# A change to a kernel

A Trainium2 kernel in Tile. Each change is traced through the code before it is run; then its result is given, and at the end why.

## The inputs

From the reference program:

~~~python
D_MODEL = 1024
BATCH = 1
SEQ = 2048
DEPTH = 2
GRID_W = 64
CTX_LEN = 256
EPS = 1e-6
N_DIR = 2
CONV_K = 3
SSD_HEADS = 6
SSD_HEAD_DIM = 64
SSD_GROUPS = 2
SSD_HPG = SSD_HEADS // SSD_GROUPS
SSD_STATE = 64
SSD_CHUNK = 128
SSD_WIDTH = SSD_HEADS * SSD_HEAD_DIM
GDN_HEADS = 4
GDN_HEAD_DIM = 64
GDN_CHUNK = 64
GDN_WIDTH = GDN_HEADS * GDN_HEAD_DIM
ATTN_Q_HEADS = 6
ATTN_KV_HEADS = 2
ATTN_GROUP = ATTN_Q_HEADS // ATTN_KV_HEADS
ATTN_HEAD_DIM = 64
ATTN_WIDTH = ATTN_Q_HEADS * ATTN_HEAD_DIM
ATTN_KV_WIDTH = ATTN_KV_HEADS * ATTN_HEAD_DIM
ATTN_BLOCK = 128
ROPE_THETA = 10000.0
D_MIX = SSD_WIDTH + GDN_WIDTH + ATTN_WIDTH
CONV_SPLITS = (SSD_WIDTH, SSD_GROUPS * SSD_STATE, SSD_GROUPS * SSD_STATE, GDN_WIDTH, GDN_WIDTH, GDN_WIDTH)
CONV_DIM = sum(CONV_SPLITS)
PROJ_SPLITS = (CONV_DIM, SSD_WIDTH, N_DIR * SSD_HEADS, GDN_WIDTH, N_DIR * GDN_HEADS, N_DIR * GDN_HEADS,
               ATTN_WIDTH, ATTN_KV_WIDTH, ATTN_KV_WIDTH, ATTN_WIDTH)
def setup_inputs(seed: int = 0) -> dict:
    key = jax.random.key(seed)
    ks = jax.random.split(key, 24)
    f32 = jnp.float32
    def nrm(k, shape, s):
        return jax.random.normal(k, shape, f32) * s
    def dt_bias_init(k, shape):
        dt = jnp.exp(jax.random.uniform(k, shape, f32, math.log(1e-3), math.log(1e-1)))
        return dt + jnp.log(-jnp.expm1(-dt))
    return {
        'x': nrm(ks[0], (BATCH, SEQ, D_MODEL), 1.0),
        'c': nrm(ks[1], (BATCH, D_MODEL), 1.0),
        'ctx': nrm(ks[2], (BATCH, CTX_LEN, D_MODEL), 1.0),
        'c_ctx': nrm(ks[3], (D_MODEL,), 1.0),
        'norm_w': 1.0 + nrm(ks[4], (DEPTH, D_MODEL), 0.02),
        'w_mod': nrm(ks[5], (DEPTH, D_MODEL, 3 * D_MODEL), D_MODEL ** -0.5),
        'b_mod': nrm(ks[6], (DEPTH, 3 * D_MODEL), 0.01),
        'w_in': nrm(ks[7], (DEPTH, D_MODEL, PROJ_DIM), D_MODEL ** -0.5),
        'conv_w': nrm(ks[8], (DEPTH, CONV_K, CONV_DIM), CONV_K ** -0.5),
        'conv_b': nrm(ks[9], (DEPTH, CONV_DIM), 0.01),
        'ssd_A_log': jnp.log(jax.random.uniform(ks[10], (DEPTH, N_DIR, SSD_HEADS), f32, 1.0, 16.0)),
        'ssd_dt_bias': dt_bias_init(ks[11], (DEPTH, N_DIR, SSD_HEADS)),
        'ssd_D': 1.0 + nrm(ks[12], (DEPTH, SSD_HEADS), 0.1),
        'ssd_norm_w': 1.0 + nrm(ks[13], (DEPTH, SSD_WIDTH), 0.02),
        'gdn_A_log': jnp.log(jax.random.uniform(ks[14], (DEPTH, N_DIR, GDN_HEADS), f32, 1.0, 16.0)),
        'gdn_dt_bias': dt_bias_init(ks[15], (DEPTH, N_DIR, GDN_HEADS)),
        'gdn_norm_w': 1.0 + nrm(ks[16], (DEPTH, GDN_HEAD_DIM), 0.02),
        'q_norm_w': 1.0 + nrm(ks[17], (DEPTH, ATTN_HEAD_DIM), 0.02),
        'k_norm_w': 1.0 + nrm(ks[18], (DEPTH, ATTN_HEAD_DIM), 0.02),
        'w_out': nrm(ks[19], (DEPTH, D_MIX, D_MODEL), D_MIX ** -0.5),
    }
def setup_inputs(seed=0):
    import zlib
    import numpy as np
    out = dict(_drawn_inputs(seed))
    spreads = {}
    factors = {'ctx': 3.143,
     'norm_w': 3.513,
     'b_mod': 3.564,
     'conv_b': 8.0,
     'ssd_D': 22.448,
     'ssd_norm_w': 14.906,
     'gdn_norm_w': 8.0,
     'q_norm_w': 8.0,
     'k_norm_w': 8.0}
    for name, (base, spread) in spreads.items():
        noise = np.random.default_rng([zlib.crc32(name.encode()), seed]).standard_normal(out[name].shape)
        drawn = base * np.exp(spread * noise) if base else spread * noise
        out[name] = jnp.asarray(drawn.astype(out[name].dtype))
    for name, factor in factors.items():
        out[name] = (out[name] * factor).astype(out[name].dtype)
    return out
~~~

## The kernel

This version passes the check below. Parts that the changes do not touch are left out, as marked.

~~~python
from contextlib import ExitStack
import numpy as np
import concourse.bass as bass
import concourse.tile as tile
from concourse import mybir
from concourse._compat import with_exitstack
F32 = mybir.dt.float32
F32R = mybir.dt.float32r
AF = mybir.ActivationFunctionType
ALU = mybir.AluOpType
AX = mybir.AxisListType
PSUM = bass.MemoryType.PSUM
DRAM = bass.MemoryType.DRAM
P = 128
D = 1024
KD = D // P
LC, LX = 256, 2048
NTOK = LC + LX
NT = NTOK // P
TC = LC // P
DEPTH = 2
# ... lines 22 to 28 left out
HS, HG, HQ, HK = 6, 4, 6, 2
GRP = [(0, 6), (6, 6), (12, 6)]
GT = 768
def rev(t):
    return TC - 1 - t if t < TC else NT + TC - 1 - t
def _consts():
    k = np.arange(P)
    kk, ii = k[:, None], k[None, :]
    same = (kk // 64) == (ii // 64)
    loc = np.arange(64)[None, :]
    kl = kk % 64
    parts = dict(
        ident=np.eye(P),
# ... lines 42 to 44 left out
        ones=np.ones((P, P)),
# ... lines 46 to 54 left out
    return off, np.concatenate(arrs, axis=1)
# ... lines 56 to 68 left out
def hybrid_kernel(ctx, tc, x, c, ctx_in, c_ctx, norm_w, w_mod, b_mod, w_in, conv_w, conv_b, ssd_A_log,
# ... lines 70 to 72 left out
    const = ctx.enter_context(tc.tile_pool(reuse_waits="tile", name="const", bufs=1))
    lay = ctx.enter_context(tc.tile_pool(reuse_waits="tile", name="lay", bufs=2))
    dram = ctx.enter_context(tc.tile_pool(name="dram", bufs=1, space=DRAM))
# ... lines 76 to 79 left out
    def cc(n):
        o, w = C_OFF[n]
        return cst[:, o:o + w]
    ident = cc("ident")
    identr = const.tile([P, P], F32R, name="identr")
# ... lines 85 to 90 left out
    with tc.tile_pool(reuse_waits="tile", name="ini", bufs=1) as ini:
# ... lines 92 to 102 left out
    qt_d = dram.tile([P, HQ, NTOK], F32, name="qt_d")
# ... lines 104 to 112 left out
    sm_d = dram.tile([HQ * NTOK], F32, name="sm_d")
    xn_d = dram.tile([NT, P, 384], F32, name="xn_d")
    mx_d = dram.tile([D, NTOK], F32, name="mx_d")
# ... lines 116 to 132 left out
    def layer_vectors(l, L, ps=None):
        lv = L[0]
        with ExitStack() as vx:
            vp = vx.enter_context(tc.tile_pool(reuse_waits="tile", name="vec", bufs=1))
            if ps is None:
                pool = vx.enter_context(tc.tile_pool(reuse_waits="tile", name="vps0", bufs=1, space=PSUM, side="right"))
                ps = lambda name: pool.tile([P, 512], F32, name=name)
# ... lines 140 to 147 left out
            pt = ps("ptv")
# ... lines 149 to 154 left out
        for o, n, src in ((0, 12, ssd_dt_bias[l].rearrange("a b -> (a b)")),
                          (12, 8, gdn_dt_bias[l].rearrange("a b -> (a b)")),
                          (20, 12, ssd_A_log[l].rearrange("a b -> (a b)")),
                          (32, 8, gdn_A_log[l].rearrange("a b -> (a b)")), (40, 6, ssd_D[l])):
            nc.sync.dma_start(rowv[:, o:o + n], src[None, :].to_broadcast([P, n]))
        for a, src in enumerate((q_norm_w, k_norm_w)):
            nc.sync.dma_start(qkw[:, a, :], src[l:l + 1, :].to_broadcast([P, 64]))
    def modulation(l, L, ps=None, parts=(0, 1), hook=None, wmp=None):
        lv, mod, rowv, qkw = L
        last = l == DEPTH - 1
        wm = w_mod[l].rearrange("(p k) n -> p k n", k=KD)
        early = ps is None
        with ExitStack() as vx:
            if ps is None:
                pool = vx.enter_context(tc.tile_pool(reuse_waits="tile", name="vps1", bufs=1, space=PSUM, side="right"))
                ps = lambda name: pool.tile([P, 512], F32, name=name, bufs=2 if name == "pmv" else 1)
            if early:
                wmp = vx.enter_context(tc.tile_pool(reuse_waits="tile", name="wm", bufs=6, side="right"))
            for nb in (0, 2, 1, 3, 4, 5):
# ... lines 174 to 176 left out
                pm = ps("pmv")[0:4, :]
                kn = 2
                for kh in range(KD // kn):
                    if hook and nb == 0 and kh == 3:
                        hook()
                    ks = slice(kn * kh, kn * kh + kn)
# ... lines 183 to 187 left out
                    eng = nc.gpsimd if kh % 2 == 1 else nc.vector
# ... lines 189 to 194 left out
                nc.vector.tensor_copy(mr, pm)
                two = cc("two")[0:4, :]
                if nb < 4:
                    pt = ps("pmt")[:, 0:8]
                    for j in range(4):
                        nc.tensor.matmul(pt[:, 2 * j:2 * j + 2], mr[:, j * P:(j + 1) * P], two, start=True, stop=True)
                    mt = mod[nb % 2][:, 4 * (nb // 2):4 * (nb // 2) + 4, :]
                    nc.vector.tensor_tensor(out=mt, in0=pt.rearrange("p (j c) -> p j c", c=2),
                                            in1=lv[:, 4 * nb:4 * nb + 4, None].to_broadcast([P, 4, 2]), op=ALU.add)
                    if nb >= 2:
                        nc.vector.scalar_tensor_tensor(out=mt, in0=mt, scalar=1.0,
                                                       in1=lv[:, 16 + 4 * nb:20 + 4 * nb, None].to_broadcast([P, 4, 2]), op0=ALU.add, op1=ALU.mult)
                else:
                    pt = ps("pmt")[0:2, :]
                    nc.tensor.matmul(pt, two, mr, start=True, stop=True)
                    bg = wmp.tile([2, 512], F32, name="bg", bufs=1)
                    nc.sync.dma_start(bg, b_mod[l:l + 1, ns].to_broadcast([2, 512]))
                    nc.vector.tensor_tensor(out=bg, in0=pt, in1=bg, op=ALU.add)
                    nc.sync.dma_start(gt_d[l, :, (nb - 4) * 512:(nb - 3) * 512], bg)
                yield
    for l in range(DEPTH):
        last = l == DEPTH - 1
        if l == 0:
            L = layer_tiles()
            def first():
                constants()
                layer_vectors(0, L)
            for _ in modulation(0, L, parts=(0,), hook=first):
                pass
            layer_rows(0, L)
        lv, mod, rowv, qkw = L
        kvx = ExitStack()
# ... lines 227 to 233 stand in the diff
            npool = ax.enter_context(tc.tile_pool(reuse_waits="tile", name="np", bufs=2))
            hp = ax.enter_context(tc.tile_pool(reuse_waits="tile", name="hp", bufs=1))
            wtp = ax.enter_context(tc.tile_pool(reuse_waits="tile", name="wtp", bufs=2))
            wp = ax.enter_context(tc.tile_pool(reuse_waits="tile", name="wp", bufs=2))
            cp = ax.enter_context(tc.tile_pool(reuse_waits="tile", name="cp", bufs=2))
            ptr = ax.enter_context(tc.tile_pool(reuse_waits="tile", name="ptr", bufs=3, space=PSUM))
            pmm = ax.enter_context(tc.tile_pool(reuse_waits="tile", name="pmm", bufs=5, space=PSUM))
            halo = hp.tile([P, NM, 2], F32, name="halo")
# ... lines 242 to 248 left out
            def qk_tile(t, ps, h0, nh):
                W = nh * 64
                sq = npool.tile([P, 5, 64], F32, name="qsq", tag="qsq", bufs=1)
                nc.scalar.activation(out=sq[:, :nh, :].rearrange("p h d -> p (h d)"), in_=ps[:, :W], func=AF.Square)
                ss = npool.tile([P, 2, 5], F32, name="qss")
                nc.vector.tensor_reduce(ss[:, 0, :nh], sq[:, :nh, :], axis=AX.X, op=ALU.add)
                nc.vector.tensor_scalar(out=ss[:, 0, :nh], in0=ss[:, 0, :nh], scalar1=1.0 / 64, scalar2=EPS,
                                        op0=ALU.mult, op1=ALU.add)
                rsqrt(ss[:, 1, :nh], ss[:, 0, :nh], nh)
                xq = npool.tile([P, 5, 64], F32, name="xq")
                nc.vector.tensor_tensor(out=xq[:, :nh, :], in0=ps[:, :W].rearrange("p (h d) -> p h d", d=64),
                                        in1=ss[:, 1, :nh, None].to_broadcast([P, nh, 64]), op=ALU.mult)
                nq = min(nh, HQ - h0)
                for a, (b, e) in enumerate(((0, nq), (nq, nh))):
                    if e > b:
                        nc.gpsimd.tensor_tensor(out=xq[:, b:e, :], in0=xq[:, b:e, :], in1=qkw[:, a:a + 1, :].to_broadcast([P, e - b, 64]), op=ALU.mult)
                if t >= TC:
                    rp = npool.tile([P, 2, 64], F32, name="rp")
                    nc.scalar.dma_start(rp, rope_in[(t - TC) * P:(t - TC + 1) * P, :].rearrange("p (a d) -> p a d", a=2))
# ... lines 268 to 284 left out
                    nc.vector.tensor_copy(hl[:, 3:5, 1, 0:1], cc("ones")[:, 0:2, None])
                qo = npool.tile([P, 5, P], F32R, name="qo", bufs=1)
                ts = slice(t * P, (t + 1) * P)
                for a, b in ((0, 3), (3, 5)):
                    pt = ptr.tile([P, 4, P], F32R, name="ptq", tag="pt")
# ... lines 290 to 301 left out
            def prep(t0, tb):
                j = 1 if t0 + tb < TC else 0
                xs = []
                for u in range(2):
# ... lines 306 to 311 left out
                    nc.vector.tensor_scalar(out=ss[:, 0:1], in0=ss[:, 0:1], scalar1=1.0 / D, scalar2=EPS,
                                            op0=ALU.mult, op1=ALU.add)
                    rsqrt(ss[:, 1:2], ss[:, 0:1], 1)
                    nc.vector.tensor_scalar(out=xt, in0=xt, scalar1=ss[:, 1:2], scalar2=None, op0=ALU.mult)
                    xs.append(xt)
                sl = slice(tb * P, tb * P + 256)
                for k2 in range(KD // 2):
                    pt = ptr.tile([P, 2, 256], F32, name="pt")
                    for kq in range(2):
                        k = 2 * k2 + kq
                        for u in range(2):
                            nc.tensor.transpose(pt[:, kq, u * P:(u + 1) * P], xs[u][:, k * P:(k + 1) * P], ident)
                    ht = xp.tile([P, 2, 256], F32, name="ht")
                    for kq in range(2):
                        k = 2 * k2 + kq
                        nc.scalar.activation(out=ht[:, kq, :], in_=pt[:, kq, :], func=AF.Identity,
                                             bias=mod[k // 4][:, k % 4, j:j + 1], scale=mod[k // 4][:, 4 + k % 4, j:j + 1])
                    ks = slice(2 * k2, 2 * k2 + 2)
                    nc.vector.tensor_copy(hi[:, ks, sl], ht)
                    nc.vector.tensor_tensor(out=lo[:, ks, sl], in0=ht, in1=hi[:, ks, sl].bitcast(F32), op=ALU.subtract)
            def load_w(c0, w):
                wh = wp.tile([P, KD, w], F32R, name="wh", tag="wh")
                wl = wp.tile([P, KD, w], F32R, name="wl", tag="wl")
                for kh in range(2):
                    ks = slice(4 * kh, 4 * kh + 4)
                    wt = wtp.tile([P, 4, w], F32, name="wt", tag="wt")
                    nc.sync.dma_start(wt, w_l[:, ks, c0:c0 + w])
                    nc.scalar.copy(out=wh[:, ks, :], in_=wt)
                    nc.vector.tensor_tensor(out=wl[:, ks, :], in0=wt, in1=wh[:, ks, :].bitcast(F32), op=ALU.subtract)
                return wh, wl
            with (tc.high_priority() if l else ExitStack()):
                prep(0, 0)
            w_first = load_w(*blocks[0][1:3])
            prep(0, 2)
# ... lines 346 to 353 stand in the diff
                            t = t0 + u
                            if bi == len(blocks) - 1 and g < 2 and u in (2, 4):
                                prep(GRP[g + 1][0], u - 2)
                            if last and t < TC and arg in (0, 2):
                                continue
                            ps = pmm.tile([P, w], F32, name="ps", tag="ps")
                            n = 0
                            for k in range(KD):
                                a = slice(u * P, (u + 1) * P)
                                for hh, ww in ((hi, wh), (hi, wl), (lo, wh)):
                                    nc.tensor.matmul(ps, hh[:, k, a], ww[:, k, :], start=(n == 0), stop=(n == 3 * KD - 1))
                                    n += 1
                            if arg < 2:
                                zw = 334 if arg == 0 else 50
                                zn = cp.tile([P, 334], F32, name="zn", tag="zn")
                                if arg == 0:
                                    nc.scalar.activation(out=zn, in_=ps, func=AF.Tanh, scale=0.5)
                                    nc.vector.scalar_tensor_tensor(out=zn, in0=zn, scalar=1.0, in1=ps, op0=ALU.add, op1=ALU.mult)
                                    nc.sync.dma_start(zn_d[t, :, 0:334], zn)
                                else:
                                    nc.vector.tensor_copy(gates[:, t, 0:6], ps[:, 50:56])
                                    nc.vector.tensor_copy(gates[:, rev(t), 6:12], ps[:, 56:62])
                                    nc.vector.tensor_copy(gates[:, t, 12:16], ps[:, 318:322])
                                    nc.vector.tensor_copy(gates[:, rev(t), 16:20], ps[:, 322:326])
                                    nc.vector.tensor_copy(gates[:, t, 20:28], ps[:, 326:334])
                                    if last and t < TC:
                                        continue
                                    for o0, s0, n0 in ((0, 0, 50), (50, 62, 256)):
                                        nc.scalar.activation(out=zn[:, o0:o0 + n0], in_=ps[:, s0:s0 + n0], func=AF.Tanh, scale=0.5)
                                        nc.vector.scalar_tensor_tensor(out=zn[:, o0:o0 + n0], in0=zn[:, o0:o0 + n0], scalar=1.0,
                                                                       in1=ps[:, s0:s0 + n0], op0=ALU.add, op1=ALU.mult)
                                    nc.sync.dma_start(zn_d[t, :, 334:640], zn[:, 0:306])
                            else:
# ... lines 387 to 394 stand in the diff
                    else:
                        for m in range(w // P):
                            ch = c0 // P + m
                            if kind == "t":
                                W = GT + 3
                                raw = cp.tile([P, W], F32, name="raw")
                                o = 2
                                if g == 0:
# ... lines 403 to 408 left out
                            for sb, (s0, sn) in enumerate(((0, 256), (256, 512)) if g == 0 else ((0, 384), (384, 384))):
                                if last and g == 0 and sb == 0 and (kind == "z" or ch in (4, 5, 6)):
# ... lines 411 to 413 left out
                                ps = pmm.tile([P, sn], F32, name="ps", tag="ps")
                                n = 0
                                for k in range(KD):
                                    for ww, hh in ((wh, hi), (wh, lo), (wl, hi)):
                                        nc.tensor.matmul(ps, ww[:, k, m * P:(m + 1) * P], hh[:, k, s0:s0 + sn],
                                                         start=(n == 0), stop=(n == 3 * KD - 1))
                                        n += 1
                                if kind == "z":
                                    z = cp.tile([P, 512], F32, name="z", tag="z", bufs=1)
                                    nc.scalar.activation(out=z[:, :sn], in_=ps, func=AF.Tanh, scale=0.5)
                                    nc.vector.scalar_tensor_tensor(out=z[:, :sn], in0=z[:, :sn], scalar=1.0, in1=ps,
                                                                   op0=ALU.add, op1=ALU.mult)
                                    nc.sync.dma_start(zt_d[(arg + m) * P:(arg + m + 1) * P,
                                                           t0 * P + s0:t0 * P + s0 + sn], z[:, :sn])
                                else:
                                    d0 = s0 + 2 if g else s0 + 1 + sb
                                    nc.scalar.copy(out=raw[:, d0:d0 + sn], in_=ps)
                            if kind == "t":
                                nc.gpsimd.tensor_copy(halo[:, ch, :], raw[:, 768:770])
                                n0 = GT if g < 2 else GT + 1
                                acc = cp.tile([P, GT + 1], F32, name="acc", tag="acc", bufs=1)
                                th = cp.tile([P, GT + 1], F32, name="th", bufs=1)
                                nc.vector.tensor_scalar(out=acc[:, :n0], in0=raw[:, 1:1 + n0], scalar1=lv[:, 43 + ch:44 + ch],
                                                        scalar2=lv[:, 65 + ch:66 + ch], op0=ALU.mult, op1=ALU.add)
                                nc.vector.scalar_tensor_tensor(out=acc[:, :n0], in0=raw[:, 0:n0], scalar=lv[:, 32 + ch:33 + ch],
                                                               in1=acc[:, :n0], op0=ALU.mult, op1=ALU.add)
                                nc.vector.scalar_tensor_tensor(out=acc[:, :n0], in0=raw[:, 2:2 + n0], scalar=lv[:, 54 + ch:55 + ch],
                                                               in1=acc[:, :n0], op0=ALU.mult, op1=ALU.add)
                                nc.scalar.activation(out=th[:, :n0], in_=acc[:, :n0], func=AF.Tanh)
                                nc.vector.scalar_tensor_tensor(out=th[:, :n0], in0=th[:, :n0], scalar=1.0, in1=acc[:, :n0],
                                                               op0=ALU.add, op1=ALU.mult)
                                r0 = slice(ch * P, (ch + 1) * P)
                                if g == 0:
                                    nc.sync.dma_start(cv_d[r0, 0:256], th[:, 0:256])
                                    nc.sync.dma_start(cv_d[r0, 256:767], th[:, 257:768])
                                else:
                                    b0 = t0 * P - 1
                                    nc.sync.dma_start(cv_d[r0, b0:b0 + n0], th[:, :n0])
# ... lines 452 to 459 stand in the diff
            def banks(nx, n):
                psx.close()
                psg[:] = [nx and psx.enter_context(tc.tile_pool(reuse_waits="tile", name="ps_x", bufs=nx, space=PSUM)),
                          psx.enter_context(tc.tile_pool(reuse_waits="tile", name="ps_g", bufs=n, space=PSUM)), 0]
# ... lines 464 to 538 stand in the diff
            def load_wo():
                wsp = bx.enter_context(tc.tile_pool(reuse_waits="tile", name="wsp", bufs=5, side="right"))
                dpool.append(wsp)
                dw = bx.enter_context(tc.tile_pool(reuse_waits="tile", name="dw", bufs=1, side="right"))
                wo = w_out[l].rearrange("(k p) n -> p k n", p=P)
                raw = []
                for k in range(KD):
                    ws = wsp.tile([P, D], F32, name="ws", tag="ws")
                    nc.sync.dma_start(ws, wo[:, k, :])
                    raw.append(ws)
                    if k >= 5 - 1:
                        split_wo(dw, raw.pop(0))
                    yield
                while raw:
                    split_wo(dw, raw.pop(0))
            def split_wo(dw, ws):
                k = len(woh)
                woh.append(dw.tile([P, D], F32R, name=f"woh{k}"))
                wol.append(dw.tile([P, D], F32R, name=f"wol{k}"))
                nc.scalar.copy(out=woh[k], in_=ws)
                nc.vector.tensor_tensor(out=wol[k], in0=ws, in1=woh[k].bitcast(F32), op=ALU.subtract)
            def sslot(name):
                return ps_s.tile([P, 512], F32, name=name, tag="s")
            def next_layer():
                if not last:
                    Ln.append(layer_tiles())
                    layer_vectors(l + 1, Ln[0], ps=sslot)
                    yield
# ... lines 567 to 577 stand in the diff
                    fl = slice(HQ * q0, HQ * (q0 + qn))
                    nc.sync.dma_start(sm[:, :w], sm_d[fl].rearrange("(p w) -> p w", w=w))
                    nc.vector.reciprocal(sm[:, :w], sm[:, :w])
                    nc.sync.dma_start(sr_d[fl].rearrange("(p w) -> p w", w=w), sm[:, :w])
                def adv(gs, n):
                    while n and gs:
                        if next(gs[0], gs) is gs:
                            gs.pop(0)
                        else:
                            n -= 1
                side_work = load_wo()
                with tc.high_priority():
# ... lines 590 to 616 stand in the diff
                for _ in side_work:
                    pass
            gpx = bx.enter_context(ExitStack())
            gp = gpx.enter_context(tc.tile_pool(reuse_waits="tile", name="gp", bufs=1))
            gqx = ExitStack()
            gq = gqx.enter_context(tc.tile_pool(reuse_waits="tile", name="gq", bufs=1))
            ot0 = TC if last else 0
            sp = gq.tile([P, NT, 20], F32, name="sp")
# ... lines 625 to 627 left out
            be = gq.tile([P, NT, 8], F32, name="be")
# ... lines 629 to 633 left out
            def gating():
                with tc.tile_pool(reuse_waits="tile", name="gw", bufs=1) as gw:
                    xg = gw.tile([P, NT, 20], F32, name="xg")
                    nc.vector.tensor_tensor(out=xg, in0=gates[:, :, 0:20], in1=rowv[:, None, 0:20].to_broadcast([P, NT, 20]), op=ALU.add)
                    e = gw.tile([P, NT, 20], F32, name="e")
                    nc.scalar.activation(out=e, in_=xg, func=AF.Abs)
                    nc.scalar.activation(out=e, in_=e, func=AF.Exp, scale=-1.0)
                    u = gw.tile([P, NT, 20], F32, name="u")
                    nc.vector.tensor_scalar(out=u, in0=e, scalar1=2.0, scalar2=None, op0=ALU.add)
# ... lines 643 to 664 left out
                    def sums(mask, o, n):
                        pa = slot("pa")
                        nc.tensor.matmul(pa[:, 0:NT * n], mask, al[:, :, o:o + n], start=True, stop=True)
                        return pa[:, 0:NT * n].rearrange("p (t h) -> p t h", h=n)
# ... lines 669 to 691 left out
                    for ch in range(2):
                        pv = sums(cc("par")[:, ch:ch + 1].to_broadcast([P, P]), 12, 8)
# ... lines 694 to 696 left out
                    for d, (m, m2, o) in enumerate((("lef", "suf", 0), ("geb", "sub", 6))):
                        nc.scalar.activation(out=ecum[:, :, o:o + 6], in_=sums(cc(m), o, 6), func=AF.Exp)
                        nc.scalar.activation(out=dtd[:, :, o:o + 6], in_=sums(cc(m2), o, 6), func=AF.Exp)
                        pv = sums(cc("ones"), o, 6)
# ... lines 701 to 704 left out
            def ssd_states(S):
                with tc.tile_pool(reuse_waits="tile", name="sw1", bufs=2) as sw:
                    nc.gpsimd.memset(S[:, 0, :, :], 0.0)
                    for t in range(NT):
                        xb = sw.tile([P, 4, P], F32, name="xb")
                        nc.sync.dma_start(xb, cv_d[0:512, t * P:(t + 1) * P].rearrange("(m p) n -> p m n", p=P))
                        pt = slot("pt")
# ... lines 712 to 722 left out
                        pst = slot("pst")
# ... lines 724 to 737 left out
            def ssd_out(S):
                with tc.tile_pool(reuse_waits="tile", name="sw2", bufs=2) as sw:
# ... lines 740 to 799 left out
                    def back(t, yf):
                        pt = slot("pt")
# ... lines 802 to 817 left out
            def gdn_pre(rq, tiles, gw):
                def front(t):
# ... lines 820 to 828 left out
                    pt = slot("ptg")
# ... lines 830 to 857 left out
                def back(t, kq, kv_, pre, ee):
                    tsl = slice(t * P, (t + 1) * P)
                    wo_ = t >= ot0
                    pv = slot("ptv")
# ... lines 862 to 895 left out
            def gdn_solve(t0, ntl):
                np_ = ntl * 16
                with tc.tile_pool(reuse_waits="tile", name="gs", bufs=1, side="right") as gs:
                    N = gs.tile([P, 32, 32], F32, name="N")
                    B = gs.tile([P, 2, 32], F32, name="B")
                    X = gs.tile([P, 2, 32, 32], F32, name="X")
# ... lines 902 to 926 left out
            def gdn_chain(rq):
# ... lines 928 to 935 left out
                with ExitStack() as gx:
                    gr = gx.enter_context(tc.tile_pool(reuse_waits="tile", name="gr2", bufs=1))
                    gw = gx.enter_context(tc.tile_pool(reuse_waits="tile", name="gw2", bufs=2))
# ... lines 939 to 944 left out
                    def prep(u):
# ... lines 946 to 978 left out
                        pv = slot("pv")
# ... lines 980 to 1049 left out
                    pend = None
                    nxt = prep(0)
                    for u in range(NT):
# ... lines 1053 to 1056 left out
                        pend = (u, ox) if ox is not None else None
                    gdn_out(*pend, rq, gw)
            def gdn_out(u, oxs, rq, gw):
# ... lines 1060 to 1064 left out
                for d, t in enumerate(tl):
                    nc.sync.dma_start(zz[:, d], zn_d[t, :, 384:640].rearrange("p (h d) -> p h d", d=64))
                    nc.gpsimd.tensor_tensor(out=ox[d], in0=op_[:, d].rearrange("p (h n) -> p h n", n=64), in1=ox[d], op=ALU.add)
# ... lines 1068 to 1070 left out
                    nc.vector.tensor_reduce(ss[:, 0, d, :], sq, axis=AX.X, op=ALU.add)
# ... lines 1072 to 1076 left out
                nc.vector.tensor_scalar(out=s0, in0=s0, scalar1=1.0 / 64, scalar2=EPS, op0=ALU.mult, op1=ALU.add)
                rsqrt(s1, s0, 8)
                nc.vector.tensor_tensor(out=s1, in0=s1, in1=rf, op=ALU.mult)
                pt = slot("pto")
                for d in range(2):
                    nc.gpsimd.tensor_tensor(out=zz[:, d], in0=zz[:, d], in1=ss[:, 1, d, :, None].to_broadcast([P, 4, 64]), op=ALU.mult)
                    nc.vector.tensor_tensor(out=ox[d], in0=ox[d], in1=zz[:, d], op=ALU.mult)
                    for m in range(2):
                        nc.tensor.transpose(pt[:, (2 * d + m) * P:(2 * d + m + 1) * P], ox[d][:, 2 * m:2 * m + 2, :].rearrange("p h n -> p (h n)"), ident)
                mt = gw.tile([P, 4, P], F32, name="mto")
                nc.scalar.activation(out=mt.rearrange("p m n -> p (m n)"), in_=pt, func=AF.Copy, scale=lv[:, 79:80])
                for d, t in enumerate(tl):
                    nc.sync.dma_start(mx_d[384:640, t * P:(t + 1) * P].rearrange("(m p) n -> p m n", p=P), mt[:, 2 * d:2 * d + 2])
            gating()
            rq = gp.tile([P, NT, 4], F32, name="rq")
            with tc.tile_pool(reuse_waits="tile", name="gw1", bufs=2, side="right") as gw:
                for t0, ntl in ((0, 2), (2, 8), (10, 8)):
                    gdn_pre(rq, range(t0, t0 + ntl), gw)
                    gdn_solve(t0, ntl)
            with tc.tile_pool(reuse_waits="tile", name="sr", bufs=1) as sr:
                S = sr.tile([P, NT, 2, 192], F32, name="S")
                ssd_states(S)
# ... lines 1099 to 1107 stand in the diff
            gpx.close()
            splx.close()
            if not last:
                kvx.close()
                wmp = bx.enter_context(tc.tile_pool(reuse_waits="tile", name="wm", bufs=4))
            dp0 = bx.enter_context(tc.tile_pool(reuse_waits="tile", name="dp0", bufs=2, side="right"))
            dp = bx.enter_context(tc.tile_pool(reuse_waits="tile", name="dp", bufs=2))
            def load_mix(t):
                ts = slice(t * P, (t + 1) * P)
                parts = []
                for c, (k0, k1) in enumerate(((0, 5), (5, 8))):
                    pl_ = (dp0, dp)[c]
                    mt = pl_.tile([P, k1 - k0, P], F32, name=f"mt{c}", bufs=1)
                    nc.sync.dma_start(mt, mx_d[k0 * P:k1 * P, ts].rearrange("(k p) n -> p k n", p=P))
                    if c == 1:
# ... lines 1123 to 1125 left out
                        q0, qn = (0, LC) if t < TC else (LC + (t - TC) // 4 * 512, 512)
                        sv = sr_d[HQ * q0:HQ * (q0 + qn)].rearrange("(m a n) -> a m n", a=2, n=qn)[:, :, t * P - q0:(t + 1) * P - q0]
# ... lines 1128 to 1132 left out
                    nc.scalar.copy(out=mh, in_=mt)
                    ml = pl_.tile([P, k1 - k0, P], F32R, name=f"ml{c}")
                    nc.vector.tensor_tensor(out=ml, in0=mt, in1=mh.bitcast(F32), op=ALU.subtract)
                    parts += [(mh[:, k], ml[:, k]) for k in range(k1 - k0)]
                return parts
            def project(ps, mix, n):
                for k, (mh, ml) in enumerate(mix):
                    for i, (a, w) in enumerate(((mh, woh), (mh, wol), (ml, woh))):
# ... lines 1141 to 1157 left out
            pend, ahead = [], next_layer()
# ... lines 1159 to 1186 left out
def kernel(**inputs):
# ... lines 1188 to 1195 left out
    for name, a in given:
        arrays[f"in_{name}_dram"] = a
        args.append(nc.dram_tensor(f"in_{name}_dram", a.shape, _mybir.dt.from_np(a.dtype), kind="ExternalInput").ap())
    for i, (shape, dtype) in enumerate(_OUTS):
        dt = _mybir.dt.from_np(np.dtype(dtype))
        args.append(nc.dram_tensor(f"out_{i}_dram", shape, dt, kind="ExternalOutput").ap())
# ... lines 1202 to 1206 left out
~~~

## The check

Each version is built for the chip and then run in the instruction-level simulator with its race detector on. The run must end, and the outputs must be finite and agree with the reference within bounds. A version can fail by a data race, a semaphore race, a deadlock, NaN or inf, wrong values, a read of memory that it has not written, or a refusal by the build. The simulator fills memory that was never written with NaN and refuses most reads of bytes that still belong to an earlier tile. Tile gives a tile its slot at its first write; tiles of one tag take their slots in the order in which the code first writes them, while other ready work may be reordered; a deadlock over slots is found when the kernel is built. The race detector takes semaphore waits and drains, with what follows from them, as order. Queue order serves between TensorE's matmuls and transposes, except in the row-tile case below; on another engine it does not order a compute instruction's write after an earlier compute instruction's read, whatever the distance. It also counts as data races, when nothing orders them, two engines on one PSUM bank and 32-partition quadrant, reads included; two matmuls from different row tiles of one tiling mode into one bank and quadrant; and two Pool instructions in which different Q7 cores both read or both write the same 16 partitions, the cores being counted from each operand's start partition. A wait on an engine's compute instruction covers its earlier compute instructions. Most reads of SBUF or PSUM bytes last written under another tensor's name are refused, padding included.

## Change 1, to the kernel above

~~~diff
--- before.py
+++ after.py
@@ -227,7 +227,7 @@
         kv = kvx.enter_context(tc.tile_pool(reuse_waits="tile", name="kv", bufs=1, side="right" if l % 2 else "left"))
         khh = kv.tile([P, HK, NTOK], F32R, name="khh")
         klo = kv.tile([65, HK, NTOK], F32R, name="klo")
-        v1 = kv.tile([P, NT, 129], F32, name="v1")
+        v1 = kv.tile([P, NT, P], F32, name="v1")
         gates = lay.tile([P, NT, 28], F32, name="gates", bufs=1)
         with ExitStack() as ax:
             xp = ax.enter_context(tc.tile_pool(reuse_waits="tile", name="xp", bufs=2))
@@ -346,8 +346,6 @@
             prep(0, 4)
             for g, (t0, ntl) in enumerate(GRP):
                 for bi, (kind, c0, w, arg) in enumerate(blocks):
-                    if g == 0 and bi == 3:
-                        nc.gpsimd.tensor_copy(v1[:, :, 64:65], cc("ones")[:, None, 0:1].to_broadcast([P, NT, 1]))
                     wh, wl = load_w(c0, w) if g or bi else w_first
                     if kind == "n":
                         for u in range(ntl):
@@ -387,8 +385,7 @@
                                 if arg == 2:
                                     qk_tile(t, ps, 0, 5)
                                 else:
-                                    nc.vector.tensor_copy(v1[:, t, 0:64], ps[:, 192:256])
-                                    nc.vector.tensor_copy(v1[:, t, 65:129], ps[:, 256:320])
+                                    nc.vector.tensor_copy(v1[:, t, :], ps[:, 192:320])
                                     qk_tile(t, ps, 5, 3)
                         if bi == len(blocks) - 1 and g < 2:
                             prep(GRP[g + 1][0], 4)
@@ -452,8 +449,7 @@
         with ExitStack() as bx:
             splx = bx.enter_context(ExitStack())
             ap_ = splx.enter_context(tc.tile_pool(reuse_waits="tile", name="ap", bufs=2))
-            spl = splx.enter_context(tc.tile_pool(reuse_waits="tile", name="spl", bufs=2))
-            vh = []
+            apz = splx.enter_context(tc.tile_pool(reuse_waits="tile", name="apz", bufs=1))
             ps_s = bx.enter_context(tc.tile_pool(reuse_waits="tile", name="ps_s", bufs=3, space=PSUM))
             ps_o = bx.enter_context(tc.tile_pool(reuse_waits="tile", name="ps_o", bufs=1, space=PSUM))
             psx, psg = bx.enter_context(ExitStack()), []
@@ -464,75 +460,98 @@
             def slot(name):
                 return psg[1].tile([P, 512], F32, name=name, tag="g")
             def aslot(name):
-                psg[2] += 1
-                if psg[0] and psg[2] > 60 and psg[2] % 4 == 0:
-                    return psg[0].tile([P, 512], F32, name=name, tag="x")
                 return ps_s.tile([P, 512], F32, name=name, tag="s")
-            banks(1, 3)
-            def unit_max(h, q0, qn, k0t, k1t, st):
-                kvh = h // 3
-                q2 = ap_.tile([P, 512], F32R, name="q2", bufs=3)
+            banks(0, 3)
+            nmz = apz.tile([P, 2, 4, 65], F32R, name="nmz")
+            nc.gpsimd.memset(nmz.bitcast(F32), 0.0)
+            def unit_max(pr, q0, qn, k0t, k1t, st):
+                h0, nu = 2 * pr, qn // P
+                q2 = ap_.tile([P, 2, 512], F32R, name="q2")
+                qm = ap_.tile([65, 2, 512], F32R, name="qm")
                 with tc.high_priority():
-                    nc.sync.dma_start(q2[:, :qn].bitcast(F32), qt_d[:, h, q0:q0 + qn])
-                qm = ap_.tile([65, 512], F32R, name="qm", bufs=3)
-                nc.gpsimd.tensor_copy(qm[0:64, :qn], q2[0:64, :qn].bitcast(F32))
+                    nc.sync.dma_start(q2[:, :, :qn].bitcast(F32), qt_d[:, h0:h0 + 2, q0:q0 + qn])
+                    nc.sync.dma_start(qm[0:64, :, :qn].bitcast(F32), qt_d[0:64, h0:h0 + 2, q0:q0 + qn])
                 st.update(q2=q2, qm=qm)
                 kn = (k1t - k0t) * P
                 pieces = [(a, min(512, kn - a)) for a in range(0, kn, 512)]
-                nm = ap_.tile([P, 4], F32, name="nm")
-                for u in range(qn // P):
-                    mx = ap_.tile([P, 8], F32, name="mx", bufs=4)
-                    for i, (a, n) in enumerate(pieces):
-                        pq = aslot("pq")
-                        nc.tensor.matmul(pq[:, :n], q2[:, u * P:(u + 1) * P], khh[:, kvh, k0t * P + a:k0t * P + a + n],
-                                         start=True, stop=True)
-                        nc.vector.tensor_reduce(mx[:, i:i + 1], pq[:, :n], axis=AX.X, op=ALU.max)
-                        yield
-                    nc.vector.tensor_reduce(nm[:, u:u + 1], mx[:, 0:len(pieces)], axis=AX.X, op=ALU.max)
-                nc.vector.tensor_scalar(out=nm[:, :qn // P], in0=nm[:, :qn // P], scalar1=-1.0, scalar2=None, op0=ALU.mult)
+                mx = ap_.tile([P, 2, 4, 5], F32, name="mx")
+                for j in range(2):
+                    kvh = (h0 + j) // 3
+                    for u in range(nu):
+                        for i, (a, n) in enumerate(pieces):
+                            pq = aslot("pq")
+                            nc.tensor.matmul(pq[:, :n], q2[:, j, u * P:(u + 1) * P], khh[:, kvh, k0t * P + a:k0t * P + a + n],
+                                             start=True, stop=True)
+                            nc.vector.tensor_reduce(mx[:, j, u, i:i + 1], pq[:, :n], axis=AX.X, op=ALU.max)
+                            yield
+                for j in range(2):
+                    nc.vector.tensor_reduce(nmz[:, j, 0:nu, 64:65], mx[:, j, 0:nu, 0:len(pieces)], axis=AX.X, op=ALU.max, negate=True)
                 for _ in range(3):
                     yield
-                pm = aslot("pm")
-                for u in range(qn // P):
-                    nc.tensor.matmul(pm[64:65, u * P:(u + 1) * P], nm[:, u:u + 1], ident, start=True, stop=True)
-                nc.vector.tensor_copy(qm[64:65, :qn], pm[64:65, :qn])
+                for j in range(2):
+                    pm = aslot("pm")
+                    for u in range(nu):
+                        nc.tensor.matmul(pm[0:65, u * P:(u + 1) * P], nmz[:, j, u, :], identr, start=True, stop=True)
+                    nc.scalar.copy(out=qm[64:65, j, :qn], in_=pm[64:65, :qn])
                 yield
-            def unit_main(h, q0, qn, k0t, k1t, st, sp=()):
-                kvh = h // 3
+            def unit_main(pr, q0, qn, k0t, k1t, st, how):
+                h0 = 2 * pr
+                kvh = (h0 // 3, (h0 + 1) // 3)
                 q2, qm = st["q2"], st["qm"]
                 po = ps_o.tile([P, 512], F32, name="po", tag="po")
-                pend = []
+                pl = ps_o.tile([P, 512], F32, name="pl", tag="pl")
+                ones = cc("ones")[:, 0:64]
+                half = (slice(0, 64), slice(64, 128))
+                pend, held, acc = [], {}, {}
+                plan = [how(kt - k0t) for kt in range(k0t, k1t)]
+                n_pl = plan.count("P") + len({e for e in plan if e != "P"})
+                done = [0]
+                def sums(src):
+                    for j in range(2):
+                        nc.tensor.matmul(pl[half[j], :qn], ones, src[:, j, :qn], start=(done[0] == 0), stop=(done[0] == n_pl - 1))
+                    done[0] += 1
                 def pv():
-                    kt, pe, ph, pl = pend.pop(0)
-                    vs = slice(kvh * 64, kvh * 64 + 65)
-                    ops = [(v1, pe)] if ph is None else [(vh[0], ph), (vh[1], ph), (vh[0], pl)]
-                    for j, (v, p) in enumerate(ops):
-                        nc.tensor.matmul(po[0:65, :qn], v[:, kt, vs], p[:, :qn], start=(kt == k0t and j == 0),
-                                         stop=(kt == k1t - 1 and j == len(ops) - 1))
+                    kt, pe = pend.pop(0)
+                    for j in range(2):
+                        nc.tensor.matmul(po[half[j], :qn], v1[:, kt, kvh[j] * 64:kvh[j] * 64 + 64], pe[:, j, :qn],
+                                         start=(kt == k0t), stop=(kt == k1t - 1))
+                    if plan[kt - k0t] == "P":
+                        sums(pe)
                 for kt in range(k0t, k1t):
                     ks = slice(kt * P, (kt + 1) * P)
-                    pt = aslot("pst")
-                    nc.tensor.matmul(pt[:, :qn], khh[:, kvh, ks], q2[:, :qn], start=True, stop=False)
-                    nc.tensor.matmul(pt[:, :qn], klo[:, kvh, ks], qm[:, :qn], start=False, stop=True)
-                    pe = ap_.tile([P, 512], F32, name="pe", bufs=4)
-                    nc.scalar.activation(out=pe[:, :qn], in_=pt[:, :qn], func=AF.Exp, scale=0.125)
-                    ph = pl = None
-                    if kt in sp:
-                        ph = spl.tile([P, 512], F32R, name="ph", bufs=2)
-                        pl = spl.tile([P, 512], F32R, name="pl", bufs=2)
-                        nc.scalar.copy(out=ph, in_=pe)
-                        nc.vector.tensor_tensor(out=pl, in0=pe, in1=ph.bitcast(F32), op=ALU.subtract)
-                    pend.append((kt, pe, ph, pl))
-                    if len(pend) > (3 if sp else 1):
+                    pe = ap_.tile([P, 2, 512], F32, name="pe", bufs=5)
+                    for j in range(2):
+                        pt = aslot("pst")
+                        nc.tensor.matmul(pt[:, :qn], khh[:, kvh[j], ks], q2[:, j, :qn], start=True, stop=False)
+                        nc.tensor.matmul(pt[:, :qn], klo[:, kvh[j], ks], qm[:, j, :qn], start=False, stop=True)
+                        nc.scalar.activation(out=pe[:, j, :qn], in_=pt[:, :qn], func=AF.Exp, scale=0.125)
+                    e = plan[kt - k0t]
+                    if e != "P":
+                        eng = nc.gpsimd if e == "G" else nc.vector
+                        if e in acc:
+                            eng.tensor_tensor(out=acc[e][:, :, :qn], in0=acc[e][:, :, :qn], in1=pe[:, :, :qn], op=ALU.add)
+                        elif e in held:
+                            acc[e] = ap_.tile([P, 2, 512], F32, name="acc" + e, bufs=1)
+                            eng.tensor_tensor(out=acc[e][:, :, :qn], in0=held[e][:, :, :qn], in1=pe[:, :, :qn], op=ALU.add)
+                        else:
+                            held[e] = pe
+                    pend.append((kt, pe))
+                    if len(pend) >= 4:
+                        pv()
                         pv()
                     yield
                 while pend:
                     pv()
-                os_ = ap_.tile([65, 512], F32, name="os_", bufs=1)
-                nc.scalar.copy(out=os_[:, :qn], in_=po[0:65, :qn])
-                ob, sb_ = (0, 64) if kvh == 0 else (1, 0)
-                nc.sync.dma_start(sm_d[None, HQ * q0 + h * qn:HQ * q0 + (h + 1) * qn], os_[sb_:sb_ + 1, :qn])
-                nc.sync.dma_start(mx_d[640 + h * 64:704 + h * 64, q0:q0 + qn], os_[ob:ob + 64, :qn])
+                for e in held:
+                    sums(acc.get(e, held[e]))
+                os_ = ap_.tile([P, 512], F32, name="os_", bufs=1)
+                nc.scalar.copy(out=os_[:, :qn], in_=po[:, :qn])
+                sm_ = ap_.tile([65, 512], F32, name="sm_", bufs=1)
+                nc.scalar.copy(out=sm_[:, :qn], in_=pl[0:65, :qn])
+                for j in range(2):
+                    f0 = HQ * q0 + (h0 + j) * qn
+                    nc.sync.dma_start(sm_d[None, f0:f0 + qn], sm_[64 * j:64 * j + 1, :qn])
+                nc.sync.dma_start(mx_d[640 + h0 * 64:768 + h0 * 64, q0:q0 + qn], os_[:, :qn])
                 yield
             Ln = []
             woh, wol, gate, dpool = [], [], [], []
@@ -567,11 +586,15 @@
                     yield from modulation(l + 1, Ln[0], ps=sslot, wmp=wmp)
                     layer_rows(l + 1, Ln[0])
             def attention():
-                big = [(h, LC + qb * 512, 512, 0, NT) for qb in range(LX // 512) for h in range(HQ)]
-                small = [] if last else [(h, 0, LC, 0, TC) for h in range(HQ)]
+                big = [(pr, LC + qb * 512, 512, 0, NT) for qb in range(LX // 512) for pr in range(HQ // 2)]
+                small = [] if last else [(pr, 0, LC, 0, TC) for pr in range(HQ // 2)]
                 sb, ss_ = [{} for _ in big], [{} for _ in small]
                 mb = [unit_max(*un, st) for un, st in zip(big, sb)]
                 ms = [unit_max(*un, st) for un, st in zip(small, ss_)]
+                def early(k):
+                    return "P"
+                def late(k):
+                    return "V" if k % 4 == 3 else "G"
                 def inv(q0, qn):
                     w = HQ * qn // P
                     sm = ap_.tile([P, 24], F32, name="sm", bufs=2)
@@ -590,27 +613,22 @@
                     for _ in mb[0]:
                         pass
                 for i, un in enumerate(big):
-                    if i == 13:
-                        for _ in range(2):
-                            vh.append(spl.tile([P, NT, 129], F32R, name=f"vh{len(vh)}", bufs=1))
-                        nc.scalar.copy(out=vh[0], in_=v1)
-                        nc.vector.tensor_tensor(out=vh[1], in0=v1, in1=vh[0].bitcast(F32), op=ALU.subtract)
-                    spn = () if i < 13 else range(NT)
                     nxt = ms[i:i + 1] + mb[i + 1:i + 2]
-                    left = (21 + 3) * (i + 1 < len(big)) + 3 * (i < len(small))
+                    left = 43 * (i + 1 < len(big)) + 7 * (i < len(small))
                     done = 0
-                    for j, _ in enumerate(unit_main(*un, sb[i], spn)):
-                        want = left * (j + 1) // (NT - 4)
+                    for j, _ in enumerate(unit_main(*un, sb[i], early if i < 4 else late)):
+                        want = left * (j + 1) // (NT - 2)
                         adv(nxt, want - done)
                         done = max(done, want)
                     adv(nxt, 99)
                     if i < len(small):
-                        for _ in unit_main(*small[i], ss_[i]):
+                        for _ in unit_main(*small[i], ss_[i], early):
                             pass
-                    if i >= 14:
-                        next(side_work, None)
-                    if i % HQ == HQ - 1:
-                        if small and i == HQ - 1:
+                    if i >= 7:
+                        for _ in range(2):
+                            next(side_work, None)
+                    if i % 3 == 2:
+                        if small and i == 2:
                             inv(0, LC)
                         inv(big[i][1], 512)
                     yield
@@ -1099,9 +1117,9 @@
                 ssd_out(S)
             gqx.close()
             att = attention()
-            for _ in range(8):
+            for _ in range(4):
                 next(att)
-            banks(0, 4)
+            banks(0, 3)
             gdn_chain(rq)
             for _ in att:
                 pass
~~~

### Trace

1. The diff, hunk by hunk.
 - `v1` goes from `[P, NT, 129]` to `[P, NT, P]` (9288 to 9216 B per partition).
 - The Pool copy of ones into column 64 is removed.
 - One `tensor_copy` of `ps[:, 192:320]` replaces two.
 - Pool `spl` and `vh` go; pool `apz` (bufs=1) comes.
 - `aslot` uses only `ps_s`; `banks(0, 3)`; new `nmz`. `unit_max` handles a head pair: `q2`, `qm`, `mx` at the pool default bufs=2, and the negated max is transposed through `nmz` and `identr`.
 - `unit_main` works on pairs: `po` and `pl` banks, `pe` bufs=5, `accG`/`accV`, `os_`, `sm_`.
 - `attention` has 12 big and 3 small pair units, new pacing (43, 7, NT - 2), and `side_work` twice per unit.
 - At the end, 4 `next(att)` and `banks(0, 3)`.

2. PSUM banks. `ps_s` has 3, `ps_o` has tags `po` and `pl` for 2, `ps_g` has 3: 8 in total. The second `banks(0, 3)` gives 8 again. This fits exactly.

3. `v1` columns. The single copy puts 128 columns in place, and `v1[:, kt, kvh[j] * 64:kvh[j] * 64 + 64]` reads 0:64 or 64:128. No printed line reads a ones column now; the sums come from `cc("ones")[:, 0:64]`. Columns and widths agree.

4. Start flags in `po` and `pl`. Both halves issue `start=True` into one bank. Can the second clear the first's bits? The Trainium skill's PSUM page says a starting matmul clears the bank only over the 32-partition quadrants it writes. Partitions 0:64 are quadrants 0-1 and 64:128 are quadrants 2-3, so the groups are independent. The contraction is 128 rows in every case, so there are no different row tiles.

5. Count of sums. Early: 18 tiles, all "P", so `n_pl` = 18 and `sums` runs once per `pv`. Late: k = 3, 7, 11, 15 are "V", the other 14 "G", so `n_pl` = 0 + 2, and the final loop over `held` calls `sums` twice. `start` falls on done 0 and `stop` on done 1. Small units use `early`, `n_pl` = 2. The counts close.

6. `pe` with 5 slots. pv(0), pv(1) are issued at k=3, pv(2), pv(3) at k=5, pv(4), pv(5) at k=7. Tile 5 needs tile 0's slot: its pv is at k=3 and its G read at k=1. Tile 7 needs tile 2's, freed by pv at k=5. The held V tile 3 is last read by the add at k=7, and tile 8 is the first to need that slot. No cycle here. At k=17, pv(14) and pv(15) run, then the drain takes 16 and 17.

7. `nmz` values. The memset covers all of it, then the reduce writes column 64 with the negated max. The product gives `pm[m, n] = nmz[n, m]`, so row 64 is the negated max per query. `pm[0:65]` is written before `pm[64:65]` is copied. The row is rounded to F32R before the transpose rather than after it, and the same shift enters numerator and denominator. Is a max reduce into an F32R output accepted by the builder? The Trainium skill does not say; this stays a small open risk.

8. Outputs. `os_` holds pair rows 0:128, sent to `mx_d[640 + h0 * 64:768 + h0 * 64]`, at most row 1024. `sm_` rows 0 and 64 are both within `pl[0:65]`, all written. `f0` matches the old layout.

9. Space in bytes per partition. Before: `q2` 6144, `qm` 6144, `nm` 32, `mx` 128, `pe` 8192, `os_` 2048, `sm` 192, `ph` and `pl` 8192, `vh` 18576: 49648. After: `q2` 8192, `qm` 8192, `mx` 320, `pe` 20480, accumulators 8192, `os_` 2048, `sm_` 2048, `sm` 192, `nmz` 2080: 51744. Growth is about 2 KiB. The whole total cannot be formed from the printed lines.

10. `q2` slots. The old line was `q2 = ap_.tile([P, 512], F32R, name="q2", bufs=3)`; the new one is `q2 = ap_.tile([P, 2, 512], F32R, name="q2")`, and `ap_` is opened with `bufs=2`. How many `q2` tiles are live at once? In layer 0 `last` is false, so `small` has 3 units. At i=0, `nxt` is `[ms[0], mb[1]]`.
 - q2 A: big 0, filled by `mb[0]`, read by every kt of `unit_main(big 0)`.
 - q2 B: small 0, filled by `ms[0]`, read by `unit_main(*small[0], ...)`, which is coded after the big loop and after `adv(nxt, 99)`.
 - q2 C: big 1, filled by `mb[1]`, advanced inside big 0's loop.

11. Position of C by hand. `left` = 43 + 7 = 50, divisor 16. After j=0 `want` = 3, after j=1 it is 6, after j=2 it is 9. `ms[0]` yields 4 (2 heads × 2 tiles × 1 piece) + 3 + 1 = 8 times. At j=2 `adv` takes its yields 7 and 8, pops it, and starts `mb[1]`: the `q2` DMA, one `pq` matmul and its reduce. So C is first written in the code after kt=2 of big 0, while kt=3 to 17 still read A.

12. Can C get a slot? B is freed only after small 0's main, coded after all of `mb[1]`. A is freed only after kt=17 of big 0. Two slots, both taken. Can the scheduler put kt=3 to 17 ahead of C's readers? Matmuls that do not depend on C may be reordered in general, so the suspicion has to be tested against the shared tags.

13. Every score tile comes from `ps_s.tile([P, 512], F32, name=name, tag="s")`. In code order of tag "s": two `pst` for kt=2, the last slots of `ms[0]`, then the first `pq` of `mb[1]`, then `pst` for kt=3. First writes of one tag happen in code order, so `pst` of kt=3 cannot be written before that `pq`. The `pq` matmul reads q2 C, whose DMA waits for A or B. A waits for the kt=3 to 17 matmuls, which write tag "s" after `pq`. B waits for small 0's matmuls, later still. The cycle closes: q2 C → release of A → `pst` kt=3 → `pq` → q2 C. `high_priority` on the DMA frees no slot.

14. Is another exit possible? The old `aslot` could use `ps_x`; the new one has only tag "s". `qm` has the same three tiles on two slots: its rows 0:64 for C are loaded at the same point. In layer 1 `small` is empty and only two tiles are live, but layer 0 comes first.

15. Remaining places. `os_` and `sm_` with one buffer are freed by their DMAs, so the next unit only waits. `accG` and `accV` have separate names, and unit i's `sums` precede unit i+1's adds in code. `mx` also has 2 slots, but small 0's is last read within `ms[0]`, so it closes.

16. Weighing. The slot cycle of steps 10 to 13 is met while Tile places slots for layer 0, under any order that keeps first writes per tag. The F32R reduce and the 2 KiB of growth are only possible refusals. The data flow, flags and indices otherwise hold. The forecast is a deadlock over the `q2` slots, found at build.

Verdict before the run: it deadlocks (chance of passing: 6 in 100).

### Result

The version deadlocked.

~~~text
DeadlockException: Deadlock detected!
Tile q2_11067 (needed by I-11069, InstDMACopy from kernel.py::472) is waiting for a slot of tag 'q2' (without tag= or offset=, a tile's tag is its name) of pool 'ap' (bufs=2); all of that tag's slots are held by q2_10872, q2_11022.
Tile qm_11068 (needed by I-11070, InstDMACopy from kernel.py::473) is waiting for a slot of tag 'qm' (without tag= or offset=, a tile's tag is its name) of pool 'ap' (bufs=2); all of that tag's slots are held by qm_10873, qm_11023.
If the tiles on a line above must be live at the same time, raise bufs= for their tag or give some of them another tag.
  line 1220, in kernel: with _tile.TileContext(nc, schedule_with_timeline_sim=True) as tc:
~~~

## Why change 1 failed

Another version passed the same check. Against the failing version:

~~~diff
--- before.py
+++ after.py
@@ -466,8 +466,8 @@
             nc.gpsimd.memset(nmz.bitcast(F32), 0.0)
             def unit_max(pr, q0, qn, k0t, k1t, st):
                 h0, nu = 2 * pr, qn // P
-                q2 = ap_.tile([P, 2, 512], F32R, name="q2")
-                qm = ap_.tile([65, 2, 512], F32R, name="qm")
+                q2 = ap_.tile([P, 2, 512], F32R, name="q2", bufs=3)
+                qm = ap_.tile([65, 2, 512], F32R, name="qm", bufs=3)
                 with tc.high_priority():
                     nc.sync.dma_start(q2[:, :, :qn].bitcast(F32), qt_d[:, h0:h0 + 2, q0:q0 + qn])
                     nc.sync.dma_start(qm[0:64, :, :qn].bitcast(F32), qt_d[0:64, h0:h0 + 2, q0:q0 + qn])
~~~

The cause is the live count in `unit_max`. It allocates `q2` and `qm` in `ap_`, opened with `bufs=2`, and the change dropped the old `bufs=3`.

In layer 0, `nxt = ms[i:i + 1] + mb[i + 1:i + 2]` fills small 0 and then big 1 while big 0 still runs. `left` is 43 + 7 = 50, so `want` is 3, 6, 9. `ms[0]` has 4 + 3 + 1 = 8 yields, so the ninth advance, after kt=2, starts `mb[1]`. Its `q2` and `qm` are third tiles. The holders `q2_10872` and `q2_11022` are likely big 0's and small 0's, and `q2_11067` is likely big 1's.

Big 0's slot needs the `pst` matmuls of kt=3 to 17. Their tag "s" tiles are first written after the `pq` of `mb[1]`, which needs the waiting `q2`. Small 0's slot is freed later still, in `unit_main(*small[0], ...)`. The deciding rule, that tiles of one tag are first written in code order, comes from the check's description; the message confirms the two full tags.

The repair's two `bufs=3` lines are a cure: at most big i, small i and big i+1 are live, so three slots suffice. The same `bufs=3` protected the passing kernel.

On a chip. The build stops while the instructions are being ordered, so no program exists and nothing reaches a chip.

The trace in hindsight. Steps 10 to 13 decided it: three live tiles, two slots, and the `pq` on tag "s" that stands before the `pst` of kt=3. Step 14 also foresaw the second line of the message, the `qm` tag. Recounted and right: `want` 3, 6, 9, the 8 yields of `ms[0]`, the sums 49648 and 51744, and the `pe` schedule.

Step 7 left the F32R reduce into `nmz` open, and step 9 could not form the space total because lines are left out. The passing version settles both: it keeps the reduce, and it fits although it adds 8192 bytes to `ap`. The other steps' accesses stand in that version too.

To carry over. When work units are regrouped and a `bufs=` is dropped, count the tiles of that tag live at once at the point where the next unit's generator starts, and follow any shared PSUM tag whose tiles are first written in code order across both units.
